# A change to a kernel

A Trainium2 kernel in raw Bass. Each change is traced through the code before it is run; then its result is given, and at the end why.

## The inputs

From the reference program:

~~~python
D_MODEL = 1024
BATCH = 1
SEQ = 256
DEPTH = 2
CTX_LEN = 256
GRID_W = 64
D_MIX = D_MODEL
DIFF_HEADS = 4
DIFF_HEAD_DIM = 32
DIFF_V_DIM = 2 * DIFF_HEAD_DIM
DIFF_WIDTH = DIFF_HEADS * DIFF_V_DIM
HGRN_HEADS = 4
HGRN_K = 128
HGRN_V = 128
HGRN_WIDTH = HGRN_HEADS * HGRN_V
HGRN_CHUNK = 32
SWA_Q_HEADS = 4
SWA_KV_HEADS = 2
SWA_GROUP = SWA_Q_HEADS // SWA_KV_HEADS
SWA_HEAD_DIM = 64
SWA_WIDTH = SWA_Q_HEADS * SWA_HEAD_DIM
WINDOW = 128
Q_BLOCK = 128
D_FF = 2816
N_EXPERTS = 8
TOP_K = 2
ROPE_BASE = 10000.0
NORM_EPS = 1e-6
IN_SIZES = (DIFF_WIDTH,) * 3 + (HGRN_WIDTH,) * 5 + (SWA_WIDTH, SWA_KV_HEADS * SWA_HEAD_DIM, SWA_KV_HEADS * SWA_HEAD_DIM)
D_IN = sum(IN_SIZES)
N_DENSE = (DEPTH + 1) // 2
N_MOE = DEPTH // 2
F32 = jnp.float32
kernel_name = 'hymba_style_diffusion_hybrid_trunk'
_drawn_inputs = setup_inputs
def setup_inputs(seed: int = 0) -> dict:
    key = jax.random.key(seed)
    ks = jax.random.split(key, 24)
    nrm = lambda k, shape, s: jax.random.normal(k, shape, F32) * s
    gain = lambda k, shape: 1.0 + 0.02 * jax.random.normal(k, shape, F32)
    return {
        'x': nrm(ks[0], (BATCH, SEQ, D_MODEL), 1.0),
        'c': nrm(ks[1], (BATCH, D_MODEL), 1.0),
        'ctx': nrm(ks[2], (BATCH, CTX_LEN, D_MODEL), 1.0),
        'c_ctx': nrm(ks[3], (D_MODEL,), 1.0),
        'ada_w': nrm(ks[4], (DEPTH, D_MODEL, 6 * D_MODEL), 0.5 * D_MODEL ** -0.5),
        'ada_b': nrm(ks[5], (DEPTH, 6 * D_MODEL), 0.02),
        'norm_mix_g': gain(ks[6], (DEPTH, D_MODEL)),
        'norm_ffn_g': gain(ks[7], (DEPTH, D_MODEL)),
        'w_in': nrm(ks[8], (DEPTH, D_MODEL, D_IN), D_MODEL ** -0.5),
        'w_out': nrm(ks[9], (DEPTH, D_MIX, D_MODEL), D_MIX ** -0.5),
        'diff_qk_norm_g': gain(ks[10], (DEPTH, 2, DIFF_HEAD_DIM)),
        'diff_lambda': nrm(ks[11], (DEPTH, 4, DIFF_HEAD_DIM), 0.1),
        'diff_subln_g': gain(ks[12], (DEPTH, DIFF_V_DIM)),
        'hgrn_lb_logits': nrm(ks[13], (2, DEPTH, HGRN_WIDTH), 0.5),
        'hgrn_norm_g': gain(ks[14], (DEPTH, HGRN_V)),
        'swa_qk_norm_g': gain(ks[15], (DEPTH, 2, SWA_HEAD_DIM)),
        'swa_sink': nrm(ks[16], (DEPTH, SWA_Q_HEADS), 0.5),
        'ffn_w1': nrm(ks[17], (N_DENSE, D_MODEL, D_FF), D_MODEL ** -0.5),
        'ffn_w3': nrm(ks[18], (N_DENSE, D_MODEL, D_FF), D_MODEL ** -0.5),
        'ffn_w2': nrm(ks[19], (N_DENSE, D_FF, D_MODEL), D_FF ** -0.5),
        'moe_router': nrm(ks[20], (N_MOE, D_MODEL, N_EXPERTS), D_MODEL ** -0.5),
        'moe_w1': nrm(ks[21], (N_MOE, N_EXPERTS, D_MODEL, D_FF), D_MODEL ** -0.5),
        'moe_w3': nrm(ks[22], (N_MOE, N_EXPERTS, D_MODEL, D_FF), D_MODEL ** -0.5),
        'moe_w2': nrm(ks[23], (N_MOE, N_EXPERTS, D_FF, D_MODEL), D_FF ** -0.5),
    }
def setup_inputs(seed=0):
    import zlib
    import numpy as np
    out = dict(_drawn_inputs(seed))
    spreads = {}
    factors = {'norm_mix_g': 6.389,
     'norm_ffn_g': 3.872,
     'diff_qk_norm_g': 8.0,
     'diff_lambda': 2.712,
     'diff_subln_g': 50.52,
     'hgrn_lb_logits': 8.0,
     'hgrn_norm_g': 6.904,
     'swa_qk_norm_g': 8.0,
     'swa_sink': 8.0}
    for name, (base, spread) in spreads.items():
        noise = np.random.default_rng([zlib.crc32(name.encode()), seed]).standard_normal(out[name].shape)
        drawn = base * np.exp(spread * noise) if base else spread * noise
        out[name] = jnp.asarray(drawn.astype(out[name].dtype))
    for name, factor in factors.items():
        out[name] = (out[name] * factor).astype(out[name].dtype)
    return out
~~~

## The kernel

This version passes the check below. Parts that the changes do not touch are left out, as marked.

~~~python
from contextlib import ExitStack
import math
import numpy as np
import concourse.bass as bass
import concourse.mybir as mybir
F32 = mybir.dt.float32
U8 = mybir.dt.uint8
BF16 = mybir.dt.bfloat16
I32 = mybir.dt.int32
ALU = mybir.AluOpType
ACT = mybir.ActivationFunctionType
AX = mybir.AxisListType
P = 128
D = 1024
KC = D // P
NT = 4
CTX_TILES, LAT_TILES = (0, 1), (2, 3)
DEPTH = 2
D_IN = 3840
D_FF = 2816
FC = D_FF // P
N_EXP = 8
EPS = 1e-6
GRID_W = 64
WINDOW = 128
NH = 4
# ... lines 27 to 32 left out
K_AT = {k: sum(K_WIDTH[j] for j in range(k)) for k in K_WIDTH}
# ... lines 34 to 82 left out
def trunk(nc, t):
    ctx = ExitStack()
    with ctx:
# ... lines 86 to 88 left out
        def S(name):
            if name not in sems:
                sems[name] = ctx.enter_context(nc.semaphore(name))
            return sems[name]
        X = sb("X", [P, NT, D])
# ... lines 94 to 98 left out
        MT = sb("MT", [P, DEPTH, 6, KC, 2])
        SC = sb("SC", [P, KC, 32])
        VECS = sb("VECS", [P, 48])
# ... lines 102 to 110 left out
        LBT = sb("LBT", [P, 6, 2, NH])
        LAM = sb("LAM", [P, DEPTH, 6])
        ROUT = sb("ROUT", [P, KC, N_EXP])
        NEGH = sb("NEGH", [P, 64])
        STAT = sb("STAT", [P, 3, 96])
        PS = ctx.enter_context(nc.psum_tensor("PS", [P, 8, 512], F32))
        def B(i):
            return PS[:, i, :]
        def kc(name, w=None):
            return K[:, K_AT[name]:K_AT[name] + (w or K_WIDTH[name])]
        ident = kc(K_ID)
        def A(at, *shape):
            n = int(np.prod(shape))
            a = int(at * 256)
            v = ARENA[:, a:a + n]
            names = "abcde"[:len(shape)]
            if len(shape) == 1:
                return v
            return v.rearrange(f"p ({' '.join(names)}) -> p {' '.join(names)}", **dict(zip(names[1:], shape[1:])))
        ST = A(100, NH, 512)
# ... lines 131 to 140 left out
        AQK = A(88, NT, 512)
        AV = A(96, NT, 256)
# ... lines 143 to 149 stand in the diff
        QKT = A(108, 4, 512)
        CT = A(116, 3, 512)
        AST = A(122, 6, 32, 2)
        EX = A(24, 4, 2, 512)
# ... lines 154 to 160 stand in the diff
        YT = A(24, 2, 512)
        ADAB = [A(124, 512), A(101, 512)]
        MROW = [A(126, 512), A(103, 512)]
        def parts(at, kib, *shape):
            v = ARENA[:, 256 * at:256 * (at + kib)].bitcast(BF16).rearrange(
# ... lines 166 to 191 left out
        RAW_AT = {"R0": A(129, KC, 512), "R1": A(145, KC, 512), "E0": A(40, KC, 512), "E1": A(72, KC, 512),
# ... lines 193 to 195 left out
        free = {6: ("norm_tp", KC)}
        loads = {place: 0 for place in RAW_AT}
        slot_users = {"W": [], "H": []}
        items = {}
        def rows_of(v):
            return v.rearrange("p k n -> p (k n)").rearrange("p (c n) -> p c n", n=D)
        def item(key, place, pieces, used, split=False, part=lambda v: v):
            loads[place] += 16 * len(pieces)
# ... lines 204 to 209 stand in the diff
            for b in BLOCKS[place]:
                free[b] = used
            if split:
                kind = "H" if place[0] == "H" else "W"
                users = slot_users[kind]
                hi, lo = (HSPLIT if kind == "H" else WSPLIT)[len(users) % 2]
                it["number"] = len(slot_users["H"]) + len(slot_users["W"]) + 1
# ... lines 217 to 223 left out
        def cols(w, a, n):
            return w.rearrange("(k p) n -> p k n", p=P)[:, :, a:a + n]
# ... lines 226 to 238 left out
        def ada_item(L, j, place):
            i, kk = divmod(j, 4)
            src = t["ada_w"][L].rearrange("(k p) n -> p k n", p=P)[:, 2 * kk:2 * kk + 2, 2048 * i:2048 * i + 2048]
# ... lines 242 to 247 left out
        for L in range(DEPTH):
# ... lines 249 to 252 left out
            for g, key in enumerate(dict.fromkeys(u[0] for u in units)):
                c0, w = next((u[3], u[4]) for u in units if u[0] == key)
                last = max(i for i, u in enumerate(units) if u[0] == key)
                if key == "c":
# ... lines 257 to 262 stand in the diff
                if L == 0:
                    for j in {1: (4, 5, 6, 7), 2: (8, 9), 3: (10, 11)}.get(g, ()):
# ... lines 265 to 272 left out
            if L == 0:
                for key in FFN_LOADS:
                    n = key[-1]
                    place = {"w1": "R0", "w3": "R0", "ada": "R1", "w2": f"R{n % 2}"}[key[0]]
                    if key[0] == "ada":
                        ada_item(1, n, place)
                    elif key[0] == "w2":
                        rows = min(4 * P, D_FF - 4 * P * n)
                        src = t["ffn_w2"][0][4 * P * n:4 * P * n + rows, :].rearrange("(c p) n -> p c n", p=P)
# ... lines 282 to 288 left out
        def raw_full(eng, key):
            it = items[key]
            eng.wait_ge(S(f"ring_full_{it['place']}"), it["full"])
            return it["raw"]
        def act_split(act, key):
            it, raw = items[key], raw_full(act, key)
            if it["slot_free"]:
                act.wait_ge(S(it["slot_free"][0]), it["slot_free"][1])
            act.activation(it["hi"], raw, ACT.Copy).then_inc(S("split_hi"), 1)
        def dve_split(dve, key):
            it = items[key]
            dve.wait_ge(S("split_hi"), it["number"])
            dve.tensor_tensor(it["lo"], it["raw"], it["hi"], ALU.subtract).then_inc(S("split_lo"), 1)
        def pe_parts(pe, key):
            it = items[key]
            pe.wait_ge(S("split_lo"), it["number"])
# ... lines 305 to 307 left out
        ENG = ("pe", "act", "dve", "pool")
        stage_count = {e: 0 for e in ENG}
        def stage_end(eng, me):
            eng.drain().then_inc(S(f"{me}_stage_done"), 1)
            stage_count[me] += 1
            for other in ENG:
                if other != me:
                    eng.wait_ge(S(f"{other}_stage_done"), stage_count[me])
# ... lines 316 to 329 left out
        for L in range(DEPTH):
# ... lines 331 to 335 left out
        def pe_ada_mm(pe, L, j):
            i, kk = divmod(j, 4)
            w = ada_view(raw_full(pe, ("ada", L, j)))
            ps = B(ADA_ACC)
            if kk == 0:
                if 3 * L + i >= 1:
                    pe.wait_ge(S("ada_row"), 3 * L + i)
                if (L, i) in ((0, 2), (1, 0)):
                    pe.wait_ge(S("ada_cp"), ada_first[L, i])
            for n in range(2):
                for g in range(4):
                    mm = pe.matmul(ps[32 * g:32 * g + 32, :], SC[:, 2 * kk + n, :], w[:, n, 512 * g:512 * g + 512],
                                   start=kk == 0 and n == 0, stop=kk == 3 and n == 1)
            if kk == 0:
                if i == 0:
                    pe.wait_ge(S("adab_loaded"), 16 * (L + 1))
                for g in range(4):
                    at = K_AT[K_E12] + 2 * (4 * i + g)
                    mm = pe.matmul(ps[32 * g:32 * g + 2, :], K[0:12, at:at + 2], ADAB[L][0:12, :], start=False, stop=False)
            mm.then_inc(S("ada_mm"), 1)
        def act_ada_row(act, L, i):
            act.wait_ge(S("ada_mm"), 12 * L + 4 * i + 4)
            if 3 * L + i >= 1:
                act.wait_ge(S("ada_spread"), ada_first[L, i])
            act.activation(MROW[L], B(ADA_ACC), ACT.Copy).then_inc(S("ada_row"), 1)
        def pe_ada_spread(pe, L, i, step):
            kind, g, r = ada_steps(L, i)[step]
            n, b = ada_first[L, i] + step, ada_bank(L, i)
            if step == 0:
                pe.wait_ge(S("ada_row"), 3 * L + i + 1)
            if n >= 1:
                pe.wait_ge(S("ada_cp"), n)
            if kind == "turned":
                for c in range(4):
                    mm = pe.matmul(B(b)[:, 8 * c:8 * c + 8], MROW[L][:, P * c:P * c + P], kc(K_SEL8), start=True, stop=True)
            else:
                rows = slice(32 * g, 32 * g + 2)
                sel = K[rows, K_AT[K_SELT] + P * r:K_AT[K_SELT] + P * r + P]
                mm = pe.matmul(B(b), sel, MROW[L][rows, :], start=True, stop=True)
            mm.then_inc(S("ada_spread"), 1)
        def dve_ada_cp(dve, L, i, step):
# ... lines 377 to 383 left out
            src = B(b)[:, 0:32].rearrange("p (c m h r) -> p m h c r", c=4, m=2, h=2)
            for m in {0: (0, 1), 1: (3,), 2: (4,)}[i]:
                ins = dve.tensor_copy(MT[:, L, m, :, :].rearrange("p (h c) r -> p h c r", h=2), src[:, m % 2])
            ins.then_inc(S("ada_cp"), 1)
        def dve_ada_gain(dve, L, m):
            g = {1: GMIX, 4: GFFN}[m]
            dve.wait_ge(S("ada_cp"), ada_first[L, 0 if m == 1 else 2] + 1)
            dve.scalar_tensor_tensor(out=MT[:, L, m, :, :], in0=MT[:, L, m, :, :], scalar=1.0, in1=bc(g[:, L, :], 2, 2),
# ... lines 392 to 401 stand in the diff
                    act.wait_ge(S("ffn_added"), 2 * x + 2)
                if which == 1:
                    act.wait_ge(S("o_added"), since(L, "o_added") + len(tt) + j + 1)
                act.activation(SQX[v][:, x, :], X[:, x, :], ACT.Square,
                               accum_out=STAT[:, 0, x:x + 1]).then_inc(S("norm_ss"), 1)
# ... lines 407 to 422 stand in the diff
                act.wait_ge(S(n + "tp"), KC * v + k + 1)
                for r in sorted({x // 2 for x in tt}):
                    act.activation(normed(v, k, r), B(turn_bank(v, k))[:, 256 * r:256 * r + 256], ACT.Identity,
                                   bias=MT[:, L, 3 * which, k, r:r + 1],
                                   scale=MT[:, L, 3 * which + 1, k, r:r + 1]).then_inc(S(n + "ht_act"), 1)
        def pool_norm(pool, v):
            n, (L, which) = "norm_", divmod(v, 2)
# ... lines 430 to 451 stand in the diff
                dve.wait_ge(S(n + "tp"), KC * v + k + 1)
                for r in sorted({x // 2 for x in tt}):
                    dve.tensor_scalar(normed(v, k, r), B(turn_bank(v, k))[:, 256 * r:256 * r + 256],
                                      MT[:, L, 3 * which + 1, k, r:r + 1], MT[:, L, 3 * which, k, r:r + 1],
                                      ALU.mult, ALU.add).then_inc(S(n + "ht_dve"), 1)
        def pe_norm(pe, L, which):
            n, tt, v = "norm_", norm_tiles(L, which), 2 * L + which
# ... lines 459 to 473 stand in the diff
        def proj_places(L):
            seen = {"act": 0, "dve": 0}
            for n, (key, u, kind, c0, w, eng) in enumerate(proj_units(L)):
                i = seen[eng]
                seen[eng] += 1
                bank = FILL_BANKS[(n - FIRST) % 2] if n >= FIRST else i % 4 if eng == "act" else 4 + i % 3
                yield key, u, kind, w, eng, bank, i
# ... lines 481 to 483 left out
        for i, at in ((1, (6, 6, 6, 7, 7)), (2, (16, 16, 17, 17, 18))):
# ... lines 485 to 489 left out
        def pe_proj_mm(pe, L, n, k):
            key, u, kind, w, eng, bank, i = list(proj_places(L))[n]
# ... lines 492 to 498 left out
        def pe_proj_first(pe, L):
            for n, (key, u, kind, w, eng, bank, i) in enumerate(list(proj_places(L))[:FIRST]):
# ... lines 501 to 514 stand in the diff
        def pe_proj_fill(pe, L, step):
            j, k = divmod(step, KC)
            if k == 0:
                key, u, kind, w, eng, bank, i = list(proj_places(L))[FIRST + j]
                if key == "bi" and u == 0 or key == "bg" and u == proj_units(L)[-1][1] - (NT if L == 0 else 2) + 1:
                    raw_full(pe, (key, L))
# ... lines 521 to 525 left out
        def act_proj_one(act, L, n):
            key, u, kind, w, eng, bank, i = list(proj_places(L))[n]
# ... lines 528 to 534 left out
            else:
                d = 0 if key == "bff" else 1
                act.activation(FG[d][:, u, :], B(bank), ACT.Sigmoid)
                act.activation(KE[d][:, u, :], B(bank), ACT.Sigmoid, scale=-1.0).then_inc(S("proj_act"), 1)
        def act_proj_first(act, L):
            if L == 0:
                act_ada_row(act, 0, 1)
            for n in range(2 * NT, 5 * NT):
                if L == 0 and n == 3 * NT:
                    act_ada_row(act, 0, 2)
                act_proj_one(act, L, n)
        def dve_proj_one(dve, L, n):
            key, u, kind, w, eng, bank, i = list(proj_places(L))[n]
            part = proj_part(L, key, u, w)
            dve.wait_ge(S("proj_mm"), since(L, "proj_mm") + n + 1)
# ... lines 550 to 555 stand in the diff
                if L == 0 and n == 7:
                    for step in range(3, 5):
                        dve_ada_cp(dve, 0, 1, step)
# ... lines 559 to 568 left out
        def dve_qk(dve, L):
# ... lines 570 to 576 left out
            dve.tensor_reduce(STAT[:, 0, 0:64], TMP.rearrange("p a (g d) -> p (a g) d", d=32), AX.X, ALU.add).then_inc(S(n + "ss"), 1)
            dve.tensor_reduce(STAT[:, 0, 64:88].rearrange("p (a g) -> p a g", g=6),
                              TMP2[:, :, 0:384].rearrange("p a (g d) -> p a g d", d=64), AX.X, ALU.add).then_inc(S(n + "ss"), 1)
            dve.wait_ge(S(n + "rstd"), since(L, n + "rstd") + 2)
            dve.tensor_tensor(a3, a3, bc(STAT[:, 2, 0:64], 2, 32), ALU.mult).then_inc(S(n + "x"), 1)
            for x in range(NT):
                v = CQKV[:, x, 0:384].rearrange("p (g d) -> p g d", d=64)
                dve.tensor_tensor(v, v, bc(STAT[:, 2, 64 + 6 * x:70 + 6 * x], 2, 64), ALU.mult).then_inc(S(n + "x"), 1)
# ... lines 585 to 593 left out
        def pool_qk(pool, L):
            n = "qk_"
            pool.wait_ge(S(n + "ss"), since(L, n + "ss") + 2)
            pool.tensor_scalar(STAT[:, 1, 0:64], STAT[:, 0, 0:64], 1.0 / 32, EPS, ALU.mult, ALU.add).then_inc(S(n + "ms"), 1)
            pool.tensor_scalar(STAT[:, 1, 64:88], STAT[:, 0, 64:88], 1.0 / 64, EPS, ALU.mult, ALU.add).then_inc(S(n + "ms"), 1)
            pool.wait_ge(S(n + "ms"), since(L, n + "ms") + 2)
            pool.tensor_tensor(STAT[:, 2, 0:64], STAT[:, 1, 0:64], NEGH[:, :], ALU.pow).then_inc(S(n + "rstd"), 1)
            pool.tensor_tensor(STAT[:, 2, 64:88], STAT[:, 1, 64:88], NEGH[:, 0:24], ALU.pow).then_inc(S(n + "rstd"), 1)
# ... lines 602 to 622 left out
        PAIRS = [slice(0, 2), slice(2, 4)]
# ... lines 624 to 676 left out
        def pe_levels(pe, L):
            ts = list(tiles(L))
            for n_level in range(-1, len(LEVELS)):
                for p in range(2):
# ... lines 681 to 688 left out
                    at = 2 * (n_level + 1) + p
                    if at >= 3:
                        pe.wait_ge(S(f"h{1 - p}_taken"), since(L, f"h{1 - p}_taken") + (at - 3) // 2 + 1)
# ... lines 692 to 704 left out
        def act_levels(act, L):
            taken = 0
# ... lines 707 to 715 left out
        def dve_take(dve, L, p, n_level):
# ... lines 717 to 720 left out
            src = PS[:, bank:bank + 2, a:].rearrange("p g (x t) -> p g x t", t=P)
            dst = ST[:, PAIRS[p], a:].rearrange("p g (x t) -> p g x t", t=P)
# ... lines 723 to 741 left out
        def pool_levels(pool, L):
# ... lines 743 to 745 left out
            for n_level in range(len(LEVELS)):
                for p in range(2):
# ... lines 748 to 764 stand in the diff
        ORDER = [(0, 1, 2, 3), (1, 0, 3, 2)]
        def pe_states(pe, L):
# ... lines 767 to 797 left out
        def act_states(act, L):
            n = "s_"
            rows, nt = out_rows(L)
# ... lines 801 to 807 left out
            for j in range(nt):
                act.wait_ge(S(n + "o"), since(L, n + "o") + j + 1)
                for h in range(NH):
                    act.activation(SQJ[:, j, P * h:P * h + P], B(j)[:, P * h:P * h + P], ACT.Square,
                                   accum_out=STAT[:, 0, 48 + NH * j + h:49 + NH * j + h]).then_inc(S(n + "sq"), 1)
        def dve_states(dve, L):
            n = "s_"
            rows, nt = out_rows(L)
            for i in range(3):
                for d in range(2):
# ... lines 818 to 821 left out
                    for h in range(NH):
# ... lines 823 to 825 left out
                        else:
                            total = TB[d][:, NT * h + x:NT * h + x + 1]
                            dve.scalar_tensor_tensor(out=SST[:, i, d, h, :], in0=SST[:, i - 1, d, h, :], scalar=total,
                                                     in1=ps, op0=ALU.mult, op1=ALU.add).then_inc(S(n + "st"), 1)
# ... lines 830 to 853 left out
        def dve_post(dve, L, step):
            n = "dp_"
            rows, nt = out_rows(L)
# ... lines 857 to 880 left out
        def pe_qkt(pe, L):
# ... lines 882 to 887 left out
            for b in range(7):
                for x in range(NT):
                    src = AQK[:, x, P * b:P * b + P] if b < 4 else CQKV[:, x, P * (b - 4):P * (b - 3)]
# ... lines 891 to 1088 left out
        def pe_ffn(pe):
            pending = []
            for key in SPLIT_ITEMS:
                if key[0] == "w2":
# ... lines 1093 to 1099 left out
                    def y_block(c, x):
                        for n, (a, w) in enumerate(((ACTH, hi), (ACTH, lo), (ACTL, hi))):
                            for h in range(2):
                                at = D * (c - 4 * key[1]) + 512 * h
# ... lines 1104 to 1146 left out
        def act_ffn(act):
            for k in range(KC):
                act.wait_ge(S("norm_ht_act" if k % 2 else "norm_ht_dve"), 8 + 2 * (k // 2 + 1))
                act.activation(HTH[:, k, :], HT[:, k, :], ACT.Copy).then_inc(S("in_hi"), 1)
            for key in SPLIT_ITEMS:
# ... lines 1152 to 1155 left out
                for c, chunk in enumerate(ffn_chunks(key)):
                    if ADA_CHUNKS.get(chunk, 0) % 4 == 3:
                        act_ada_row(act, 1, ADA_CHUNKS[chunk] // 4)
# ... lines 1159 to 1162 left out
                            act.wait_ge(S("ffn_lo"), i - 3)
                        act.activation(UT[:, i % 4, :], B(i % 3), ACT.Silu).then_inc(S("ffn_u"), 1)
# ... lines 1165 to 1171 stand in the diff
                dve.tensor_tensor(HTL[:, k, :], HT[:, k, :], HTH[:, k, :], ALU.subtract).then_inc(S("in_lo"), 1)
            pending = []
            for key in SPLIT_ITEMS:
# ... lines 1175 to 1200 left out
                if key[0] == "w3":
                    for c in range(len(chunks)):
                        i = 4 * key[1] + c
                        dve.wait_ge(S("ffn_hi"), i + 1)
# ... lines 1205 to 1210 stand in the diff
                                      ALU.mult).then_inc(S("ffn_gated"), 1)
                for h in range(2):
                    c = slice(512 * h, 512 * h + 512)
                    dve.wait_ge(S("ffn_gated"), 2 * x + h + 1)
                    dve.tensor_tensor(X[:, x, c], X[:, x, c], FTMP[:, 2 * x + h, :], ALU.add).then_inc(S("ffn_added"), 1)
        SLOTS = 96
        NPIECE, NSLOT = 24, 8
        HALF, HB = D_FF // 2, FC // 2
        RAW = [A(at, 3 * D) for at in (40, 52, 64, 76, 96, 108, 0, 12)]
# ... lines 1220 to 1242 left out
        def pe_route(pe):
# ... lines 1244 to 1247 left out
            def rows(x, k):
# ... lines 1249 to 1255 left out
            pe.wait_ge(S(n + "xn"), 14)
            for k in range(KC):
# ... lines 1258 to 1264 stand in the diff
            mm.then_inc(S("r_logits"), 1)
            for k in range(4):
                mm = rows(0, k)
            mm.then_inc(S("r_rows"), 1)
            pe.wait_ge(S("r_lgt"), 1)
            for x in range(2):
                mm = pe.transpose(B(LTBANK)[:, 8 * x:8 * x + 8], LGT[0:N_EXP, P * x:P * x + P], ident[0:N_EXP, 0:N_EXP])
# ... lines 1272 to 1286 left out
        def dve_route(dve):
# ... lines 1288 to 1292 left out
            def low_rows(j):
                x, c = j // 2, slice(512 * (j % 2), 512 * (j % 2) + 512)
                dve.wait_ge(S("r_high"), j + 1)
                dve.tensor_tensor(XLL[:, x, c], B(j), XLH[:, x, c], ALU.subtract).then_inc(S("r_low"), 1)
# ... lines 1297 to 1311 left out
            dve.tensor_tensor(RT[:, 8, :, :], RT[:, 3, :, :], RT[:, 4, :, :], ALU.add).then_inc(S("r_sel"), 1)
# ... lines 1313 to 1356 left out
        YBLOCKS = [(HB * half + a, HB * half + b) for half in range(2) for a, b in ((0, 3), (3, 6), (6, 9), (9, HB))]
        def hidden_columns(b):
            c0, c1 = next((c0, c1) for c0, c1 in YBLOCKS if c0 <= b < c1)
# ... lines 1360 to 1380 left out
        def sp_piece(sp, i, e, q, first=False):
# ... lines 1382 to 1387 left out
            if q < 16:
# ... lines 1389 to 1391 left out
                src = w.rearrange("a (k p) n -> p (a k) n", p=P)
                dst = RAW[q % NSLOT][:, 0:2 * HALF].rearrange("p (k n) -> p k n", k=2)
            else:
                c0, c1 = YBLOCKS[q - 16]
                w = t["moe_w2"][0, bass.ds(e, 1), P * c0:P * c1, :]
                src = w.rearrange("a (p c) n -> p (a c) n", p=P)
                dst = RAW[q % NSLOT][:, 0:D * (c1 - c0)].rearrange("p (c n) -> p c n", n=D)
# ... lines 1399 to 1426 left out
        def pe_moe(pe):
# ... lines 1428 to 1443 left out
            def y_piece(i, q):
                pe.wait_ge(S("m_lo"), NPIECE * i + q + 1)
                hi, lo = WHI[q % NSLOT], WLO[q % NSLOT]
                c0, c1 = YBLOCKS[q - 16]
                for c in range(c0, c1):
# ... lines 1449 to 1452 left out
                    for h in range(2):
                        at = D * (c - c0) + 512 * h
# ... lines 1455 to 1536 left out
        def dve_moe(dve):
            def body(i, e):
                for q in range(NPIECE):
                    n = piece_words(q)
                    dve.wait_ge(S(f"m_raw{q % NSLOT}"), 16 * (3 * i + q // NSLOT + 1))
                    dve.tensor_tensor(WLO[q % NSLOT][:, 0:n], RAW[q % NSLOT][:, 0:n], WHI[q % NSLOT][:, 0:n],
                                      ALU.subtract).then_inc(S("m_lo"), 1)
# ... lines 1544 to 1569 left out
        def dve_moe_last(dve):
            dve.drain().then_inc(S("y_added"), 1)
            dve.wait_ge(S("y_added"), 1)
            dve.tensor_tensor(Y, Y, gate(1, 1, 1).unsqueeze(1).to_broadcast([P, 2, D]), ALU.mult).then_inc(S("y_gated"), 1)
            dve.wait_ge(S("y_gated"), 1)
            dve.tensor_tensor(X[:, 2:4, :], X[:, 2:4, :], Y, ALU.add).then_inc(S("x_gained"), 1)
# ... lines 1576 to 1581 left out
            for j, (x, h) in enumerate(LAST_PARTS):
                dve.wait_ge(S("y_last_scattered"), j + 1)
                v = X[:, 2 + x, 512 * h:512 * h + 512]
                dve.tensor_tensor(v, B(j), v, ALU.add).then_inc(S("x_done"), 1)
# ... lines 1586 to 1593 left out
        ROW_LOADS = [(0, 8, t["c_ctx"].rearrange("(k p) -> k p", p=P)),
# ... lines 1595 to 1598 left out
        ROWS_BANK = 5
        def pe_rows(pe):
            pe.wait_ge(S("rows_loaded"), 16 * len(ROW_LOADS))
            pe.transpose(B(ROWS_BANK)[:, 0:64], ROWS[0:64, :], ident[0:64, 0:64]).then_inc(S("rows_turned"), 1)
        def dve_setup(dve):
            step = [0]
            def then(ins):
# ... lines 1606 to 1613 stand in the diff
            then(dve.tensor_scalar(NSINK[:, :, :], SINK[:, :, :], -1.0, None, ALU.mult))
            for L in range(DEPTH):
                then(dve.tensor_scalar(SUBG[:, L, :], SUBG[:, L, :], 0.2 + 0.6 * math.exp(-0.3 * L), None, ALU.mult))
# ... lines 1617 to 1623 stand in the diff
                    then(dve.tensor_reduce(LAM[:, L, j:j + 1], LAMV[:, L, 2 * j, :], AX.X, ALU.add))
            dve.sem_inc(S("lam_ready"), 1)
            dve.wait_ge(S("setup_exp"), 1)
            then(dve.tensor_tensor(LBT[:, 3, :, :], LBT[:, 1, :, :], LBT[:, 2, :, :], ALU.add))
            then(dve.reciprocal(LBT[:, 3, :, :], LBT[:, 3, :, :]))
            then(dve.tensor_tensor(LBT[:, 1, :, :], LBT[:, 1, :, :], LBT[:, 3, :, :], ALU.mult))
            then(dve.tensor_tensor(LBT[:, 2, :, :], LBT[:, 2, :, :], LBT[:, 3, :, :], ALU.mult))
            then(dve.tensor_tensor(LBT[:, 2, :, :], LBT[:, 2, :, :], LBT[:, 1, :, :], ALU.add))
            then(dve.tensor_tensor(LBT[:, 4, :, :], LBT[:, 2, :, :], LBT[:, 1, :, :], ALU.subtract))
            then(dve.tensor_scalar(LBT[:, 5, :, :], LBT[:, 4, :, :], -1.0, 1.0, ALU.mult, ALU.add))
            for L in range(DEPTH):
                lam_init = 0.8 - 0.6 * math.exp(-0.3 * L)
                then(dve.tensor_tensor(LAM[:, L, 4:5], LAM[:, L, 3:4], LAM[:, L, 2:3], ALU.subtract))
                then(dve.tensor_scalar(LAM[:, L, 5:6], LAM[:, L, 4:5], -lam_init, None, ALU.add))
# ... lines 1638 to 1643 stand in the diff
        def act_silu_c(act):
            act.wait_ge(S("filled"), 1)
            act.wait_ge(S("vecs_copied"), 1)
# ... lines 1647 to 1672 stand in the diff
                for dst, src in it["loads"]:
                    sp.dma_start(dst, src).then_inc(S(f"ring_full_{it['place']}"), 16)
            sp_moe(sp)
            for j, (x, h) in enumerate(LAST_PARTS):
                c = slice(512 * h, 512 * h + 512)
                sp.wait_ge(S("x_done"), j + 1)
                sp.dma_start(t["out"][0, P * x:P * x + P, c], X[:, 2 + x, c]).then_inc(S("stored"), 16)
            sp.wait_ge(S("stored"), 16 * len(LAST_PARTS))
        @block.tensor
        def _(pe):
# ... lines 1683 to 1685 left out
            for j in range(3):
                pe_ada_mm(pe, 0, j)
            for L in range(DEPTH):
                for stage in (pe_mix, pe_levels, pe_states, pe_out):
                    stage(pe, L)
                    stage_end(pe, "pe")
# ... lines 1692 to 1705 stand in the diff
                    if stage:
                        stage(act, L)
                    stage_end(act, "act")
# ... lines 1709 to 1723 stand in the diff
                        pool_clear(pool)
# ... lines 1725 to 1733 stand in the diff
            for L in range(DEPTH):
                dve_mix(dve, L)
                stage_end(dve, "dve")
                dve_levels(dve, L)
                stage_end(dve, "dve")
                dve_states(dve, L)
                stage_end(dve, "dve")
                dve_out(dve, L)
                stage_end(dve, "dve")
# ... lines 1743 to 1749 stand in the diff
            dve_moe_last(dve)
_INS = ['x', 'c', 'ctx', 'c_ctx', 'ada_w', 'ada_b', 'norm_mix_g', 'norm_ffn_g', 'w_in', 'w_out',
# ... lines 1752 to 1767 left out
~~~

## The check

Each version is built for the chip and then run in the instruction-level simulator with its race detector on. The run must end, and the outputs must be finite and agree with the reference within bounds. A version can fail by a data race, a semaphore race, a deadlock, NaN or inf, wrong values, a read of memory that it has not written, or a refusal by the build. The simulator fills memory that was never written with NaN and refuses most reads of bytes that still belong to an earlier tile.

## Change 1, to the kernel above

~~~diff
--- before.py
+++ after.py
@@ -143,7 +143,8 @@
         CQKV = A(100, NT, 512)
         MIXAC = A(88, NT, 512)
         MIXB = A(16, NT, 512)
-        XN = A(24, NT, D)
+        XN = [[A(24, D), A(28, D), A(100, D), A(104, D)], [A(24 + 4 * x, D) for x in range(NT)],
+              [A(113 + 4 * x, D) for x in range(NT)], [A(24 + 4 * x, D) for x in range(NT)]]
         HT = A(0, KC, 512)
         TMP = A(108, NT, 512)
         TMP2 = A(116, NT, 512)
@@ -154,7 +155,7 @@
         AT = A(124, 2, 512)
         SQ = A(124, NT, 256)
         SQJ = A(40, NT, 512)
-        SQX = [A(0, NT, D), A(93, NT, D), A(93, NT, D), A(20, NT, D)]
+        SQX = [A(108, NT, D), A(93, NT, D), A(93, NT, D), A(20, NT, D)]
         LAMV = A(68, DEPTH, 4, 32)
         ROWS = A(57, P)
         MASKF = A(60, len(LEVELS) * P)
@@ -204,6 +205,7 @@
             it = dict(place=place, full=loads[place], raw=part(RAW_AT[place]),
                       place_free=sorted({free[b] for b in BLOCKS[place] if b in free}),
                       loads=[(ada_view(RAW_AT[place]) if where == "ada" else
+                              RAW_AT[place][:, where[1]:where[2], :] if isinstance(where, tuple) else
                               RAW_AT[place][:, :, where] if where else rows_of(part(RAW_AT[place])), src)
                              for where, src in pieces])
             items[key] = it
@@ -257,6 +259,8 @@
                     pieces = [(slice(64 * n, 64 * n + 64), cols(t["w_in"][L], C_C + 64 * h, 64))
                               for n, h in enumerate((0, 2, 1, 3))]
                     pieces.append((slice(256, 512), cols(t["w_in"][L], C_C + 256, 256)))
+                elif (key, L) == ("aqk", 0):
+                    pieces = [(("rows", a, a + 4), cols(t["w_in"][L], c0, w)[:, a:a + 4, :]) for a in (0, 4)]
                 else:
                     pieces = [(slice(0, w), cols(t["w_in"][L], c0, w))]
                 item((key, L), f"R{g % 2}", pieces, ("proj_mm", since(L, "proj_mm") + last + 1))
@@ -392,10 +396,12 @@
                                      op0=ALU.add, op1=ALU.mult).then_inc(S("ada_gained"), 1)
         def norm_tiles(L, which):
             return list(range(NT)) if which == 0 else list(tiles(L))
-        def act_squares(act, v):
+        def act_squares(act, v, some=range(NT)):
             L, which = divmod(v, 2)
             tt = norm_tiles(L, which)
             for j, x in enumerate(tt):
+                if x not in some:
+                    continue
                 if v == 0 and x % 2 == 0:
                     act.wait_ge(S("ctx_loaded" if x == 0 else "x_loaded"), 16)
                 if v == 2:
@@ -407,16 +413,34 @@
         def normed(v, k, r):
             return HTR[:, k, :] if v == 3 else HT[:, k, 256 * r:256 * r + 256]
         def turn_bank(v, k):
-            return (0, 1, 2, 3, 5, 0, 1, 2)[k] if v == 0 else k % 4
+            return k % 4
+        def half_bank(k):
+            at = 256 * (k // 2 % 2)
+            return B(2 * (k % 2) + k // 4)[:, at:at + 256]
+        def half_turned(eng, L, r, k):
+            before = KC * (2 * L if r == 0 else L)
+            eng.wait_ge(S(("norm_tp", "lat_tp")[r]), before + 4 * (k // 4) + 2 * (k % 2) + 2)
+        def act_norm_half(act, L, r):
+            for k in range(1, KC, 2):
+                half_turned(act, L, r, k)
+                act.activation(normed(2 * L, k, r), half_bank(k), ACT.Identity, bias=MT[:, L, 0, k, r:r + 1],
+                               scale=MT[:, L, 1, k, r:r + 1]).then_inc(S("norm_ht_act"), 1)
+        def act_norm_first(act, L):
+            if L == 0:
+                act_squares(act, 0, CTX_TILES)
+                act_ada_row(act, 0, 0)
+                act.wait_ge(S("ada_gained"), 1)
+            act_norm_half(act, L, 0)
+            if L == 0:
+                act_load(act)
+                act_squares(act, 0, LAT_TILES)
+            else:
+                act_squares(act, 2, (3,))
+            act_norm_half(act, L, 1)
+            if L == 0:
+                act_setup(act)
         def act_norm(act, L, which):
             n, tt, v = "norm_", norm_tiles(L, which), 2 * L + which
-            if v == 0:
-                act_setup(act)
-            if v == 0:
-                act_squares(act, 0)
-            if v == 0:
-                act_ada_row(act, 0, 0)
-                act.wait_ge(S("ada_gained"), 1)
             if v == 1:
                 act_split(act, SPLIT_ITEMS[0])
             for k in range(1, KC, 2):
@@ -430,22 +454,52 @@
             tt = norm_tiles(L, which)
             a, b = tt[0], tt[-1] + 1
             pool.wait_ge(S(n + "ss"), 4 * v + len(tt))
-            if v == 0:
+            pool.tensor_scalar(STAT[:, 1, a:b], STAT[:, 0, a:b], 1.0 / D, EPS, ALU.mult, ALU.add).then_inc(S(n + "ms"), 1)
+            pool.wait_ge(S(n + "ms"), 3 * L + 3)
+            pool.tensor_tensor(STAT[:, 2, a:b], STAT[:, 1, a:b], NEGH[:, 0:b - a], ALU.pow).then_inc(S(n + "rstd"), 1)
+        def pool_norm_half(pool, L, r):
+            a, b = 2 * r, 2 * r + 2
+            pool.wait_ge(S("norm_ss"), 8 * L + b)
+            if L == 0:
                 pool.wait_ge(S("filled"), 2)
-            pool.tensor_scalar(STAT[:, 1, a:b], STAT[:, 0, a:b], 1.0 / D, EPS, ALU.mult, ALU.add).then_inc(S(n + "ms"), 1)
-            pool.wait_ge(S(n + "ms"), v + 1)
-            pool.tensor_tensor(STAT[:, 2, a:b], STAT[:, 1, a:b], NEGH[:, 0:b - a], ALU.pow).then_inc(S(n + "rstd"), 1)
-        def dve_norm(dve, L, which):
-            n, tt, v = "norm_", norm_tiles(L, which), 2 * L + which
-            if v == 0:
-                dve_setup(dve)
-            dve.wait_ge(S(n + "rstd"), v + 1)
-            for x in tt:
-                dve.tensor_scalar(XN[:, x, :], X[:, x, :], STAT[:, 2, x:x + 1], None, ALU.mult).then_inc(S(n + "xn"), 1)
-            if v == 0:
+            pool.tensor_scalar(STAT[:, 1, a:b], STAT[:, 0, a:b], 1.0 / D, EPS, ALU.mult, ALU.add).then_inc(S("norm_ms"), 1)
+            pool.wait_ge(S("norm_ms"), 3 * L + r + 1)
+            pool.tensor_tensor(STAT[:, 2, a:b], STAT[:, 1, a:b], NEGH[:, 0:2], ALU.pow).then_inc(S("norm_rstd"), 1)
+        def dve_norm_rows(dve, L, r):
+            dve.wait_ge(S("norm_rstd"), 3 * L + r + 1)
+            for x in (CTX_TILES, LAT_TILES)[r]:
+                dve.tensor_scalar(XN[2 * L][x], X[:, x, :], STAT[:, 2, x:x + 1], None,
+                                  ALU.mult).then_inc(S("norm_xn"), 1)
+        def dve_norm_half(dve, L, r):
+            for k in range(0, KC, 2):
+                half_turned(dve, L, r, k)
+                dve.tensor_scalar(normed(2 * L, k, r), half_bank(k), MT[:, L, 1, k, r:r + 1], MT[:, L, 0, k, r:r + 1],
+                                  ALU.mult, ALU.add).then_inc(S("norm_ht_dve"), 1)
+        def dve_norm_first(dve, L):
+            if L == 0:
+                dve_norm_rows(dve, 0, 0)
                 dve_ada_cp(dve, 0, 0, 0)
                 dve_ada_gain(dve, 0, 1)
                 dve.wait_ge(S("ada_gained"), 1)
+            dve_norm_half(dve, L, 0)
+            dve_norm_rows(dve, L, 1)
+            dve_norm_half(dve, L, 1)
+        def pe_norm_half(pe, L, r):
+            pe.wait_ge(S("norm_xn"), 8 * L + 2 * r + 2)
+            for k in (0, 2, 1, 3, 4, 6, 5, 7):
+                for x in (CTX_TILES, LAT_TILES)[r]:
+                    mm = pe.transpose(half_bank(k)[:, P * (x % 2):P * (x % 2) + P], XN[2 * L][x][:, P * k:P * k + P], ident)
+                mm.then_inc(S(("norm_tp", "lat_tp")[r]), 1)
+        def pe_norm_first(pe, L):
+            pe_norm_half(pe, L, 0)
+            if L == 0:
+                pe_ada_mm(pe, 0, 3)
+                pe_ada_spread(pe, 0, 0, 0)
+        def dve_norm(dve, L, which):
+            n, tt, v = "norm_", norm_tiles(L, which), 2 * L + which
+            dve.wait_ge(S(n + "rstd"), 3 * L + 3)
+            for x in tt:
+                dve.tensor_scalar(XN[v][x], X[:, x, :], STAT[:, 2, x:x + 1], None, ALU.mult).then_inc(S(n + "xn"), 1)
             if v == 1:
                 dve_split(dve, SPLIT_ITEMS[0])
             for k in range(0, KC, 2):
@@ -459,15 +513,11 @@
             nr = len({x // 2 for x in tt})
             pe.wait_ge(S(n + "xn"), 4 * v + len(tt))
             for k in range(KC):
-                if v == 0 and k == 5:
-                    pe_ada_mm(pe, 0, 3)
-                    pe_ada_spread(pe, 0, 0, 0)
-                ahead = 5 if v == 0 else 4
-                if k >= ahead:
-                    taken = k - ahead
+                if k >= 4:
+                    taken = k - 4
                     pe.wait_ge(S(n + ("ht_act" if taken % 2 else "ht_dve")), 8 * v + nr * (taken // 2 + 1))
                 for x in tt:
-                    mm = pe.transpose(B(turn_bank(v, k))[:, P * x:P * x + P], XN[:, x, P * k:P * k + P], ident)
+                    mm = pe.transpose(B(turn_bank(v, k))[:, P * x:P * x + P], XN[v][x][:, P * k:P * k + P], ident)
                 mm.then_inc(S(n + "tp"), 1)
         FIRST = 6 * NT
         FILL_BANKS = (7, 6)
@@ -501,14 +551,18 @@
                 if L == 0:
                     for what, *args in ADA_IN_PROJ.get(n, ()):
                         (pe_ada_mm if what == "mm" else pe_ada_spread)(pe, 0, *args)
-                if u == 0:
+                if u == 0 and n + L > 0:
                     raw_full(pe, (key, L))
                 banks = 4 if eng == "act" else 3
                 if i >= banks:
                     pe.wait_ge(S(f"proj_{eng}"), since(L, f"proj_{eng}") + i - banks + 1)
                 for k in range(KC):
-                    if n == 0:
-                        pe.wait_ge(S("norm_ht_act" if k % 2 else "norm_ht_dve"), 16 * L + 2 * (k // 2 + 1))
+                    if n == 0 and L == 0 and k % 4 == 0:
+                        pe.wait_ge(S("ring_full_R0"), items[key, L]["full"] - 16 * (1 - k // 4))
+                    if n == 1 and k == 4:
+                        pe_norm_half(pe, L, 1)
+                    if n in (0, 2):
+                        pe.wait_ge(S("norm_ht_act" if k % 2 else "norm_ht_dve"), 16 * L + 2 * n + k // 2 + 1)
                     pe_proj_mm(pe, L, n, k)
         def gate_units(L):
             return len(proj_units(L)) - FIRST - NT
@@ -550,6 +604,8 @@
             dve.tensor_copy({"aqk": AQK, "c": CQKV, "av": AV}[key][:, u, part], B(bank)[:, part]).then_inc(S("proj_dve"), 1)
         def dve_proj_first(dve, L):
             for n in range(2 * NT):
+                if L == 0 and n == 2:
+                    dve_setup(dve)
                 if L == 0 and n == 6:
                     for step in range(3):
                         dve_ada_cp(dve, 0, 1, step)
@@ -748,17 +804,17 @@
                     for d in POOL_SIDES:
                         hgrn_double(pool, L, d, p, n_level)
         def pe_mix(pe, L):
-            pe_norm(pe, L, 0)
+            pe_norm_first(pe, L)
             pe_proj_first(pe, L)
             pe_qkt(pe, L)
             pe_att(pe, L)
         def act_mix(act, L):
-            act_norm(act, L, 0)
+            act_norm_first(act, L)
             act_proj_first(act, L)
             act_qkt(act, L)
             act_att(act, L)
         def dve_mix(dve, L):
-            dve_norm(dve, L, 0)
+            dve_norm_first(dve, L)
             dve_proj_first(dve, L)
             dve_qkt(dve, L)
             dve_att(dve, L)
@@ -1165,7 +1221,7 @@
                     else:
                         act.wait_ge(S("ffn_act"), i + 1)
                         act.activation(ACTH[:, i, :], UT[:, i % 4, :], ACT.Copy).then_inc(S("ffn_hi"), 1)
-            act_squares(act, 2)
+            act_squares(act, 2, (0, 1, 2))
         def dve_ffn(dve):
             for k in range(KC):
                 dve.wait_ge(S("in_hi"), k + 1)
@@ -1205,6 +1261,8 @@
                         dve.tensor_tensor(ACTL[:, i, :], UT[:, i % 4, :], ACTH[:, i, :],
                                           ALU.subtract).then_inc(S("ffn_lo"), 1)
             for x in range(NT):
+                if x == 3:
+                    dve_norm_rows(dve, 1, 0)
                 dve.wait_ge(S("ffn_y"), x + 1)
                 for h in range(2):
                     dve.tensor_tensor(FTMP[:, 2 * x + h, :], B(2 * x + h), gate(0, 1, x // 2)[:, 512 * h:512 * h + 512],
@@ -1258,7 +1316,7 @@
                 if k >= 4:
                     logits(k - 4)
                 for x in LAT_TILES:
-                    mm = pe.transpose(B(turn_bank(3, k))[:, P * x:P * x + P], XN[:, x, P * k:P * k + P], ident)
+                    mm = pe.transpose(B(turn_bank(3, k))[:, P * x:P * x + P], XN[3][x][:, P * k:P * k + P], ident)
                 mm.then_inc(S(n + "tp"), 1)
             for k in range(4, KC):
                 mm = logits(k)
@@ -1606,8 +1664,6 @@
                 step[0] += 1
                 ins.then_inc(S("setup_step"), 1)
                 dve.wait_ge(S("setup_step"), step[0])
-            dve.wait_ge(S("rows_turned"), 1)
-            dve.tensor_copy(VECS[:, :], B(ROWS_BANK)[:, 16:64]).then_inc(S("vecs_copied"), 1)
             dve.wait_ge(S("vecs_copied"), 1)
             dve.wait_ge(S("small_loaded"), 16 * len(SMALL))
             then(dve.tensor_copy(M8.rearrange("p n t -> p (n t)"), MASKF))
@@ -1617,7 +1673,7 @@
             l0, l1 = LBL[:, :, 0, :], LBL[:, :, 1, :]
             then(dve.tensor_tensor(LBT[:, 0, :, :], l0, l1, ALU.max))
             then(dve.tensor_tensor(LBT[:, 1, :, :], l0, LBT[:, 0, :, :], ALU.subtract))
-            dve.tensor_tensor(LBT[:, 2, :, :], l1, LBT[:, 0, :, :], ALU.subtract).then_inc(S("lb_ready"), 1)
+            dve.tensor_tensor(LBT[:, 2, :, :], l1, LBT[:, 0, :, :], ALU.subtract).then_inc(S("lam_ready"), 1)
             for L in range(DEPTH):
                 for j in range(2):
                     then(dve.tensor_tensor(LAMV[:, L, 2 * j, :], LAMV[:, L, 2 * j, :], LAMV[:, L, 2 * j + 1, :], ALU.mult))
@@ -1638,6 +1694,12 @@
         def dve_fill(dve):
             dve.memset(SC[:, :, :], 0.0).then_inc(S("filled"), 1)
             dve.memset(NEGH[:, :], -0.5).then_inc(S("filled"), 1)
+            dve.wait_ge(S("rows_turned"), 1)
+            dve.tensor_copy(VECS[:, :], B(ROWS_BANK)[:, 16:64]).then_inc(S("vecs_copied"), 1)
+        def act_load_rows(act):
+            for r0, r1, src in ROW_LOADS:
+                act.dma_start(ROWS[r0:r1, :], src).then_inc(S("rows_loaded"), 16)
+            act.dma_start(ADAB[0][0:12, :], t["ada_b"][0].rearrange("(a n) -> a n", n=512)).then_inc(S("adab_loaded"), 16)
         def act_load(act):
             for dst, src in SMALL:
                 act.dma_start(dst, src, allow_slow_non_contiguous=True).then_inc(S("small_loaded"), 16)
@@ -1647,26 +1709,22 @@
             act.activation(SC[:, :, 0:2], B(ROWS_BANK)[:, 0:16].rearrange("p (r k) -> p k r", r=2),
                            ACT.Silu).then_inc(S("sc_ready"), 1)
         def act_setup(act):
-            act.wait_ge(S("lb_ready"), 1)
-            act.wait_ge(S("lam_ready"), 1)
+            act.wait_ge(S("lam_ready"), 2)
             act.activation(LAM[:, :, 2:4], LAM[:, :, 0:2], ACT.Exp)
             act.activation(LBT[:, 1:3, :, :], LBT[:, 1:3, :, :], ACT.Exp).then_inc(S("setup_exp"), 1)
         FFN_STAGE = 4
-        EARLY_STAGE = 8
+        EARLY_STAGE = 7
         @block.sync
         def _(sp):
-            for r0, r1, src in ROW_LOADS:
-                sp.dma_start(ROWS[r0:r1, :], src).then_inc(S("rows_loaded"), 16)
             sp.dma_start(K[:, :], t["consts"]).then_inc(S("consts_loaded"), 16)
             sp.dma_start(X[:, 0:2, :], t["ctx"][0].rearrange("(a p) n -> p a n", p=P)).then_inc(S("ctx_loaded"), 16)
-            sp.dma_start(X[:, 2:4, :], t["x"][0].rearrange("(a p) n -> p a n", p=P)).then_inc(S("x_loaded"), 16)
             for key, it in items.items():
-                if key[0] == "ada" and key[2] == 0:
-                    L = key[1]
-                    if L == 1:
-                        for other in ENG:
-                            sp.wait_ge(S(f"{other}_stage_done"), FFN_STAGE)
-                    sp.dma_start(ADAB[L][0:12, :], t["ada_b"][L].rearrange("(a n) -> a n", n=512)).then_inc(
+                if key == ("c", 0):
+                    sp.dma_start(X[:, 2:4, :], t["x"][0].rearrange("(a p) n -> p a n", p=P)).then_inc(S("x_loaded"), 16)
+                if key == ("ada", 1, 0):
+                    for other in ENG:
+                        sp.wait_ge(S(f"{other}_stage_done"), FFN_STAGE)
+                    sp.dma_start(ADAB[1][0:12, :], t["ada_b"][1].rearrange("(a n) -> a n", n=512)).then_inc(
                         S("adab_loaded"), 16)
                 for sem, value in it["place_free"]:
                     sp.wait_ge(S(sem), value)
@@ -1692,14 +1750,13 @@
                 if L == 0:
                     pe_norm(pe, L, 1)
                     pe_ffn(pe)
-                    stage_end(pe, "pe")
                 else:
                     pe_route(pe)
             pe_moe(pe)
             pe_moe_last(pe)
         @block.scalar
         def _(act):
-            act_load(act)
+            act_load_rows(act)
             act_silu_c(act)
             for L in range(DEPTH):
                 for stage in (act_mix, act_levels, act_states, act_out):
@@ -1709,15 +1766,14 @@
                 act_norm(act, L, 1)
                 if L == 0:
                     act_ffn(act)
-                    stage_end(act, "act")
                 else:
                     act_route(act)
             act_moe(act)
         @block.gpsimd
         def _(pool):
             for L in range(DEPTH):
-                if L == 0:
-                    pool_norm(pool, 0)
+                pool_norm_half(pool, L, 0)
+                pool_norm_half(pool, L, 1)
                 for stage in (pool_qk, pool_levels, pool_states):
                     stage(pool, L)
                     if L == 1 and stage == pool_states:
@@ -1725,9 +1781,6 @@
                     stage_end(pool, "pool")
                 pool_norm(pool, 2 * L + 1)
                 stage_end(pool, "pool")
-                if L == 0:
-                    pool_norm(pool, 2)
-                    stage_end(pool, "pool")
         @block.vector
         def _(dve):
             dve_fill(dve)
@@ -1743,7 +1796,6 @@
                 dve_norm(dve, L, 1)
                 if L == 0:
                     dve_ffn(dve)
-                    stage_end(dve, "dve")
                 else:
                     dve_route(dve)
             dve_moe(dve)
~~~

### Trace

1. The diff, hunk by hunk.
- `XN` becomes per-version lists: 24..32 and 100..108 KiB (v=0), 24..40 (v=1, v=3), 113..129 (v=2). `SQX[0]` moves from 0 to 108..124.
- `item` accepts tuple pieces, and `("aqk",0)` is loaded as two k-halves into R0.
- `act_squares` takes a subset. New half-norm functions exist on all four engines, using `half_bank` (PSUM banks 0 to 3) and a new semaphore `lat_tp`.
- `norm_ms` and `norm_rstd` thresholds become 3L-based.
- `pe_proj_first` has new waits on `ring_full_R0`, `norm_ht_*`, and a mid-group `pe_norm_half(pe, L, 1)`.
- `dve_setup` moves to projection n=2; the `VECS` copy moves to `dve_fill`; `lb_ready` merges into `lam_ready`.
- Row loads and ADAB[0] move to the ACT queue; the `x` load moves to just before item `("c",0)`.
- The FFN `stage_end` disappears on four engines, and `EARLY_STAGE` goes 8 to 7.

2. Do the norm counters agree? `norm_ss`: v=0, 1 and 2 give 4 each, so `8 * L + b` is 2, 4 for L=0 and 10, 12 for L=1; v=3 ends at 14, which `pe_route` expects of `norm_xn` as well. Pool adds three `norm_ms` per layer, waited as 3L+1, 3L+2, 3L+3, and `norm_rstd` likewise. `norm_xn` at L=1, r=0 is waited at 10 and r=1 at 12, after 8 earlier ones. These agree.

3. Are the turned halves read from the right place? PE order is k = 0,2,1,3,4,6,5,7. `half_bank` puts 0,2 in bank 0, 1,3 in bank 2, 4,6 in bank 1, 5,7 in bank 3. `half_turned` waits 2 for k=0,2; 4 for k=1,3; 6 for k=4,6; 8 for k=5,7. Each bank is full before a reader enters it, so PE has left that bank × quadrant. DVE uses banks 0, 1 and ACT 2, 3. `norm_tp` gets 8 per v, keeping `KC * v` for v=1 and v=3; `lat_tp` gets 8 per layer. Good.

4. Can the latent transposes overwrite context data? They run at n=1, k=4. By then n=0 has waited for `norm_ht_dve` ≥ 16L+4 (k=6) and `norm_ht_act` ≥ 16L+4 (k=7), so both readers are finished. n=1's accumulation is in bank 5 (4 + 1 % 3), and the transposes are in 0 to 3; a zero region covers one bank only, so its bits survive. n=2 waits for counts 5 to 8. ACT projections in banks 0 to 3 start at n=8, later on PE.

5. Is there a cycle around `dve_setup`? DVE reaches it after evacuating n=0 and 1. PE needs, for n=1, `norm_xn` 4, produced by `dve_norm_rows(0, 1)` earlier on DVE. ACT issues `act_load` after `act_norm_half(0,0)`, then squares the latents, norms them, and only then waits for `lam_ready` 2. Both increments come from `dve_setup` and 2 is the total. `setup_exp` follows. No engine waits backwards.

6. Does `GMIX` exist before `dve_ada_gain`, now ahead of setup? Its declaration is left out. If it is a view of `VECS`, the copy is now in `dve_fill`, and `vecs_copied` gates `act_silu_c`, which gates the ada matmuls, spread and `ada_cp`. The printed 64-row transpose with 48 columns kept fits that view.

7. The removed barrier at the end of the FFN. `dve_norm_rows(dve, 1, 0)` runs at x=3, after banks 0 to 5 are gated. It waits for `norm_rstd` 4, which needs `norm_ss` 10, which needs `ffn_added` 4; that was issued already. PE's transposes then write banks 0 to 3, free. n=0 and n=1 use banks 4 and 5, whose reads preceded `norm_xn` 10. n=2 uses bank 6, gated by latent `norm_ht_dve`, after x=3 on DVE. Stage counts: 4 for L=0, three more gives 7, matching `EARLY_STAGE`. The positions of `FTMP`, `UT` and `ACTL` against 113..129 and 0..16 are left out.

8. Arena moves in layer 0: XN latents at 100..108 are under `CQKV`. DVE writes `CQKV` from n=4, after `proj_mm` 5, and PE did the latent transposes in n=1. `SQX[0]` ends at 124, where `ADAB[0]` begins: 108 + 16 = 124. `free[6]` at `norm_tp` 8 now means context only, while the latents no longer occupy 24..40. Closed as far as the lines show.

9. The two-piece `aqk` load. SP runs
`sp.dma_start(dst, src).then_inc(S(f"ring_full_{it['place']}"), 16)` twice back to back, with no wait between them. `loads[place] += 16 * len(pieces)` makes `full` 32 if R0 had no earlier load; in general it is base+32. PE does
`pe.wait_ge(S("ring_full_R0"), items[key, L]["full"] - 16 * (1 - k // 4))`, so at k=0 it waits for base+16 and at k=4 for base+32. Does base+16 identify the first piece?

10. Both DMAs are in flight on one semaphore. The Trainium skill's DMA page states that each engine's completion is a separate +1, that two transfers on the same queue are not ordered in completion, and that two DMAs in flight sharing one semaphore can let a wait for the first one's count pass on the second's increments. So base+16 may be 10 from piece 0 and 6 from piece 1, or all of piece 1. PE would then read `raw` rows k=0..3 while piece 0 is still landing. Nothing else covers it: `norm_ht_dve` says nothing of R0, and the `raw_full` for this unit was removed by `n + L > 0`.

11. Do the other waits have this shape? `rows_loaded`, `small_loaded` and the other printed `ring_full` waits through `raw_full` ask for the total of everything issued. `m_raw` is one semaphore per slot, and `ctx_loaded` and `x_loaded` are separate. `adab_loaded` 16 for L=0 is safe because L=1's load is held behind `FFN_STAGE`. The partial wait in step 9 is the only one found that different increments can meet.

12. Weighing. Counters, banks and deadlock chains close on printed lines; a few arena overlaps cannot be seen. The standing finding is the partial wait on `ring_full_R0`, reached at the first projection matmul on every schedule. It is a wait satisfiable by either of two unordered DMAs, so the forecast is a semaphore race report. The doubt left is whether the detector treats two DMAs of one issuing queue as ordered, in which case the version would pass.

Verdict before the run: it fails with a semaphore race (chance of passing: 35 in 100).

### Result

The version failed with a semaphore race.

~~~text
SemaphoreRace: PE (I-550) waits for semaphore $102 ring_full_R0 >= 32, which can be met by SP (I-59) (incremented it to 32) and also by SP (I-60) (incremented it to 48): on hardware the wait may pass after either.
~~~

## Trying a fix

Steps 9 and 10 found it: the wait for `ring_full_R0` >= 32 is the `k == 0` wait, I-59 and I-60 are the two `aqk` pieces, and 48 is `full`. Each piece needs its own semaphore, which keeps both loads in flight.

~~~diff
--- before.py
+++ after.py
@@ -202,5 +202,5 @@
             return v.rearrange("p k n -> p (k n)").rearrange("p (c n) -> p c n", n=D)
         def item(key, place, pieces, used, split=False, part=lambda v: v):
-            loads[place] += 16 * len(pieces)
+            loads[place] += 16 * (1 if key == ("aqk", 0) else len(pieces))
             it = dict(place=place, full=loads[place], raw=part(RAW_AT[place]),
                       place_free=sorted({free[b] for b in BLOCKS[place] if b in free}),
@@ -552,5 +552,5 @@
                     for what, *args in ADA_IN_PROJ.get(n, ()):
                         (pe_ada_mm if what == "mm" else pe_ada_spread)(pe, 0, *args)
-                if u == 0 and n + L > 0:
+                if u == 0:
                     raw_full(pe, (key, L))
                 banks = 4 if eng == "act" else 3
@@ -558,6 +558,6 @@
                     pe.wait_ge(S(f"proj_{eng}"), since(L, f"proj_{eng}") + i - banks + 1)
                 for k in range(KC):
-                    if n == 0 and L == 0 and k % 4 == 0:
-                        pe.wait_ge(S("ring_full_R0"), items[key, L]["full"] - 16 * (1 - k // 4))
+                    if n == 0 and L == 0 and k == 4:
+                        pe.wait_ge(S("aqk_rest"), 16)
                     if n == 1 and k == 4:
                         pe_norm_half(pe, L, 1)
@@ -1729,6 +1729,7 @@
                 for sem, value in it["place_free"]:
                     sp.wait_ge(S(sem), value)
-                for dst, src in it["loads"]:
-                    sp.dma_start(dst, src).then_inc(S(f"ring_full_{it['place']}"), 16)
+                for j, (dst, src) in enumerate(it["loads"]):
+                    full = "aqk_rest" if key == ("aqk", 0) and j == 1 else f"ring_full_{it['place']}"
+                    sp.dma_start(dst, src).then_inc(S(full), 16)
             sp_moe(sp)
             for j, (x, h) in enumerate(LAST_PARTS):
~~~

Only the first piece now brings `ring_full_R0` to 32, and only the second raises `aqk_rest` to 16. Later R0 loads wait for `proj_mm`, after both PE waits, and `item` lowers their totals by 16. One more semaphore is allocated. The main doubt is a second fault: the arena overlaps around the removed FFN barrier and `XN[2]` rest on left-out lines. Passing is more likely than not. Chance of passing: 71 in 100.

The patched version passed the check.

The pass bears out the cause and forecast. The patch cures the fault: `raw_full` now counts the first piece on `ring_full_R0`, and `aqk_rest` counts the second. The patched version was not run on a chip. SP still issues both pieces back to back, and PE can still start on the first, so nothing of the change is given up beyond one more semaphore. The printed lines show no other place to mend.

## Why change 1 failed

The rule that decides the case is on the Trainium skill's DMA page: two DMAs from one queue are not ordered in completion, and two in flight on one semaphore can fill each other's count. A chip could meet the fault too: PE may read rows k=0..3 before all of piece 0 has landed. Before the change the load was one piece, and `raw_full` waited for its whole count.

The trace in hindsight. The forecast was right, and steps 9 and 10 decided it. Step 9 left the base open; the message fixes it at 16. In step 10 "or all of piece 1" goes too far: each piece covers 128 partitions, so both run on the same 16 engines, and an engine's increment lands only after its earlier writes. The mixed count in that step is possible and is enough for the fault. Step 12's doubt, that the detector might treat one queue's DMAs as ordered, is settled for the increments of these two: it does not. Step 6 leans on the left-out declaration of `GMIX`; steps 7 and 8 lean on left-out arena placements and projection order. The failing run does not test those, but the patched version, which keeps those lines, passed the simulator.

To carry over. When several DMAs raise one semaphore, check each wait for less than the total of what can be in flight: a partial count does not say which transfer landed. It is safe only if every increment that it does not count is ordered after the wait or after the increments that it counts. Otherwise wait for the total, order the later transfer, or give it its own semaphore.
